# A change to a kernel

A Trainium2 kernel in raw Bass. Each change is traced through the code before it is run; then its result is given, and at the end why.

## The inputs

From the reference program:

~~~python
D_MODEL = 1024
BATCH = 1
SEQ = 128
DEPTH = 2
DEC_BATCH = 1
DEC_SEQ = 256
PAST_LEN = 128
GRID_W = 64
N_EVEN = (DEPTH + 1) // 2
N_ODD = DEPTH // 2
D_A = D_MODEL // 2
D_B = D_MODEL // 2
B_GROUPS = 4
CHUNK = 128
D_EVEN_IN = 3 * D_A + 2 * D_B
D_C = D_MODEL // 4
C_GROUPS = 4
C_GW = D_C // C_GROUPS
N_HEADS = 12
QK_NOPE = 64
QK_ROPE = 32
V_DIM = 64
Q_LORA = 384
KV_LORA = 256
D_ODD_IN = D_C + Q_LORA + KV_LORA + QK_ROPE
ROPE_BASE = 10000.0
Q_BLOCK = 128
N_GROUPS_MOE = 4
EXPERTS_PER_GROUP = 4
N_EXPERTS = N_GROUPS_MOE * EXPERTS_PER_GROUP
TOP_K = 2
D_EXPERT = 256
EPS = 1e-6
MOD_SCALE = 0.5
kernel_name = "hybrid_diffusion_prefix_step"
~~~

The reference program's inputs, by name, type and shape:

~~~text
x_prompt: float32 [1, 128, 1024]
x_sample: float32 [1, 256, 1024]
cache_ckv: float32 [1, 1, 128, 256]
cache_kpe: float32 [1, 1, 128, 32]
c: float32 [1, 1024]
c_ctx: float32 [1024]
mod_w: float32 [2, 1024, 6144]
mod_b: float32 [2, 6144]
norm1_g: float32 [2, 1024]
norm2_g: float32 [2, 1024]
ev_w_in: float32 [1, 1024, 2560]
ev_conv_w: float32 [1, 3, 512]
ev_sgu_norm_g: float32 [1, 512]
ev_sgu_w: float32 [1, 4, 128, 128]
ev_sgu_b: float32 [1, 4, 128]
ev_w_out: float32 [1, 1024, 1024]
od_w_in: float32 [1, 1024, 928]
od_q_norm_g: float32 [1, 384]
od_w_uq: float32 [1, 384, 1152]
od_kv_norm_g: float32 [1, 256]
od_w_ukv: float32 [1, 256, 1536]
od_w_out: float32 [1, 1024, 1024]
moe_wg: float32 [2, 1024, 4]
moe_bg: float32 [2, 4]
moe_we: float32 [2, 1024, 4, 4]
moe_be: float32 [2, 4, 4]
moe_w1: float32 [2, 16, 1024, 256]
moe_w3: float32 [2, 16, 1024, 256]
moe_w2: float32 [2, 16, 256, 1024]
final_norm_g: float32 [1024]
~~~

## The kernel

This version passes the check below. Parts that the changes do not touch are left out, as marked.

~~~python
from contextlib import ExitStack
# ... lines 2 to 7 stand in the diff
P = 128
D = 1024
DC = D // P
TILES = 3
T = TILES * P
# ... lines 13 to 16 left out
QL, KVL, DCF = 384, 256, 256
Z_Q, Z_KV, Z_PE, Z_END = DCF, DCF + QL, DCF + QL + KVL, DCF + QL + KVL + ROPE
# ... lines 19 to 29 stand in the diff
            ev_w_in, ev_conv_w, ev_sgu_norm_g, ev_sgu_w, ev_sgu_b, ev_w_out, od_w_in, od_q_norm_g,
# ... lines 31 to 38 stand in the diff
                sems[name] = ctx.enter_context(nc.semaphore(name))
# ... lines 40 to 50 stand in the diff
        xn = sb("xn", [P, TILES, D])
        yT = sb("yT", [P, DC, T])
# ... lines 53 to 59 stand in the diff
        gcol = sb("gcol", [P, 2, 2, DC])
        minus_half = sb("minus_half", [P, 1])
        ss = sb("ss", [P, 2 * TILES])
        rstd = sb("rstd", [P, 2 * TILES])
        convw = sb("convw", [P, 3, 4])
        sgug = sb("sgug", [P, 4])
        qg = sb("qg", [P, 3])
# ... lines 67 to 78 stand in the diff
        pr = scratch(1920, 384)
        cv = scratch(2304, 384)
        sguw = scratch(2688, 512).rearrange("p (g n) -> p g n", g=4)
        sguT = scratch(3200, 512).rearrange("p (g n) -> p g n", g=4)
# ... lines 83 to 97 left out
        psum_of = scratch(9828, 3, OB)
        pinv = scratch(9832, 3, OB)
        ktmp = scratch(9840, 64, OB).rearrange("p (k n) -> p k n", k=4)
        qnT = hT[:, 0:3, :]
# ... lines 102 to 111 stand in the diff
        def probs(t):
            return pr_s[:, (0, P, P + T)[t]:(P, P + T, P + 2 * T)[t]]
# ... lines 114 to 124 stand in the diff
            cursor[0] = s0 + n
# ... lines 126 to 132 stand in the diff
            loads.append((s0, src, shape, waits))
        def mod_items(l, i, limit=NSLOT):
# ... lines 135 to 137 left out
                     (DC, 512), ("mod_mm", 3 * l + i + 1), limit)
        def expert_places(l):
# ... lines 140 to 146 stand in the diff
            s0 = landed[name][0]
            return pool[:, s0 * SLOT:s0 * SLOT + a * b].rearrange("p (a b) -> p a b", a=a)
        mod_items(0, 0)
        for name, at, used in (("v", 2048, ("v_mm", 3)), ("gate_c", 512, ("conv_mm", 4)), ("xa", 1024, ("conv_mm", 4)),
# ... lines 151 to 157 left out
        places = [expert_places(0)]
# ... lines 159 to 172 left out
        def arrived(eng, name):
            s0, value = landed[name]
            eng.wait_ge(S(f"slot{s0}"), value)
        class Chain:
            def __init__(self, eng, name):
                self.eng, self.sem, self.n, self.turn, self.per = eng, S(name), 0, None, 0
            def link(self, ins):
                self.n += 1
                ins.then_inc(self.sem, 1)
                self.eng.wait_ge(self.sem, self.n if self.turn is None else self.turn * self.per + self.n)
# ... lines 183 to 187 left out
        def norm_columns(l, w):
            i, v = ((0, 0), (1, 1))[w]
# ... lines 190 to 205 stand in the diff
                s, w = 3 * u + k, (moe_w1, moe_w3, moe_w2)[k]
                sp.dma_start(pool[:, s * SLOT:(s + 1) * SLOT],
                             w[l, bass.ds(e, 1)].rearrange("a (p c) n -> p (a c n)", p=P)).then_inc(S(f"slot{s}"), 16)
            def experts(l):
# ... lines 210 to 229 stand in the diff
            for n in range(split, len(loads)):
# ... lines 231 to 233 left out
        def _(gps):
# ... lines 235 to 240 stand in the diff
                gps.wait_ge(S(name + "_ss"), n)
# ... lines 242 to 253 stand in the diff
                root("qc", t + 1, t, QL)
# ... lines 255 to 260 stand in the diff
        def _(act):
            a_ = nc.scalar
            ch = Chain(act, "act_chain")
            def row(src, n):
# ... lines 265 to 272 left out
            for dst, src in early:
                act.dma_start(dst, src).then_inc(S("early"), 16)
# ... lines 275 to 291 left out
            for dst, src in late:
                act.dma_start(dst, src).then_inc(S("late"), 16)
# ... lines 294 to 296 left out
            def squares(name, ready, dst, src, out):
                act.wait_ge(S(ready[0]), ready[1])
                a_.activation(dst, src, ACT.Square, accum_out=out).then_inc(S(name + "_ss"), 1)
# ... lines 300 to 311 left out
            def router_exps(l):
                act.wait_ge(*L(l, "gdiff", 1))
# ... lines 314 to 336 stand in the diff
                    a_.activation(ga[:, n // 2, (n % 2) * 512:(n % 2 + 1) * 512], ps[:, 6 + n % 2, :], ACT.Copy) \
# ... lines 338 to 340 left out
            a_.activation(cs32[:, :, 0:2], condraw[:, :, :].rearrange("p r c -> p c r"), ACT.Silu).then_inc(S("cs32"), 1)
            norm_squares("early", 16 * N_EARLY)
            norm_evacuate(0, 0)
            for t in range(TILES):
# ... lines 345 to 350 stand in the diff
            act.wait_ge(S("sgu_tr"), 1)
            a_.activation(sguT, ps[:, 1, :].rearrange("p (g n) -> p g n", g=4), ACT.Copy).then_inc(S("sguT"), 1)
# ... lines 353 to 358 stand in the diff
            norm_squares("x2", 0)
            norm_evacuate(1, 0)
            for t in range(TILES):
                act.wait_ge(S("z_mm"), 2 * t + 2)
                ch.link(a_.activation(z[:, t, 512:Z_END], ps[:, 2 * t + 1, 0:Z_END - 512], ACT.Copy))
                act.sem_inc(S("z_high"), 1)
# ... lines 365 to 369 left out
            for cc in range(3):
                act.wait_ge(S("qn_tr"), cc + 1)
                a_.activation(qnT[:, cc, :], ps[:, cc, 0:T], ACT.Copy, scale=qg[:, cc:cc + 1]).then_inc(S("qnT"), 1)
# ... lines 373 to 377 left out
            for h in range(NH):
                act.wait_ge(S("k_mm"), h + 1)
                a_.activation(kT[0:NOPE, h % 2, :], ps[0:NOPE, 0, :], ACT.Copy).then_inc(S("kT"), 1)
                act.wait_ge(S("nmax"), h + 1)
                for t in range(TILES):
                    s_ap, p_ap = scores(t), probs(t)
                    ins = a_.activation(p_ap, s_ap, ACT.Exp, bias=nmax[:, t:t + 1], scale=SCALE,
                                        accum_out=psum_of[:, t:t + 1])
                ins.then_inc(S("probs"), 1)
# ... lines 387 to 392 stand in the diff
            gate_rows(1, 1)
            norm_squares("x2", TILES)
# ... lines 395 to 401 left out
        def _(dve):
            v_ = nc.vector
            ch = Chain(dve, "dve_chain")
            link = ch.link
            def mod_round(l, i):
# ... lines 407 to 409 left out
                v_.tensor_tensor(mrow[l][:, i, :], ps[:, 7, :], mrow[l][:, i, :], ALU.add).then_inc(S("mod_row"), 1)
                dve.wait_ge(*L(3 * l + i, "mod_cmm", 1))
                link(v_.tensor_copy(modcol[l][:, i].rearrange("p c v r -> p (c v r)"), ps[:, 6, 0:4 * DC]))
                dve.sem_inc(S("mod_col"), 1)
# ... lines 414 to 418 left out
            def normalise(k):
                for t in range(TILES):
                    dve.wait_ge(*L(k, "norm_root", t + 1))
                    v_.tensor_scalar(xn[:, t, :], x[:, t, :], rstd[:, t:t + 1], None, ALU.mult).then_inc(S("norm_xn"), 1)
# ... lines 423 to 431 left out
            def project_out(l):
                dve.wait_ge(*L(2 * l + 0, "gate_rows", 4))
                for t in range(TILES):
# ... lines 435 to 438 left out
                    v_.tensor_tensor(x[:, t, :], x[:, t, :], xn[:, t, :], ALU.add).then_inc(S("x1"), 1)
            def first_of(dst, values, top):
                b = (P, TILES, 4)
                link(v_.tensor_tensor(R["cand"], values, top.broadcast_to(b), ALU.is_equal))
                link(v_.tensor_tensor(R["cand"], R["cand"], first.broadcast_to(b), ALU.mult))
                link(v_.tensor_reduce(R["cmax"], R["cand"], AX, ALU.max))
# ... lines 445 to 450 stand in the diff
                glog, elog = R["logits"][:, :, 0:NG], R["logits"][:, :, NG:].rearrange("p t (g e) -> p t g e", g=NG)
                link(v_.tensor_reduce(R["gmax"], glog, AX, ALU.max))
                v_.tensor_tensor(R["gdiff"], glog, R["gmax"].broadcast_to(b), ALU.subtract).then_inc(S("gdiff"), 1)
# ... lines 454 to 460 left out
                v_.tensor_tensor(R["ediff"], R["top2"], R["top1"], ALU.subtract).then_inc(S("ediff"), 1)
                first_of(R["hot2"], R["rest"], R["top2"])
                dve.wait_ge(*L(l, "gexp", 1))
                link(v_.tensor_reduce(R["gsum"], R["gexp"], AX, ALU.add))
                dve.wait_ge(*L(l, "eexp", 1))
# ... lines 466 to 501 stand in the diff
            norm_evacuate(0, 0)
            for t in range(TILES):
                dve.wait_ge(S("v_root"), t + 1)
                v_.tensor_scalar(vn[:, t, :], ps[:, t, :], rstd[:, 3 + t:4 + t], None, ALU.mult).then_inc(S("vn"), 1)
            dve.wait_ge(S("late"), 16 * (N_LATE + 4))
            for j in range(4):
# ... lines 508 to 512 left out
                dve.sem_inc(S("gated"), 1)
# ... lines 514 to 519 left out
                v_.tensor_tensor(yT[:, j, :], cv, ps[:, b2, 0:T], ALU.mult).then_inc(S("y_conv"), 1)
            for g in range(4):
# ... lines 522 to 527 left out
                dve.sem_inc(S("y_sgu"), 1)
            mod_round(0, 1)
            project_out(0)
# ... lines 531 to 537 stand in the diff
            normalise(2)
# ... lines 539 to 542 left out
            for t in range(TILES):
                dve.wait_ge(S("qc_root"), t + 1)
                v_.tensor_scalar(z[:, t, Z_Q:Z_KV], z[:, t, Z_Q:Z_KV], rstd[:, t:t + 1], None, ALU.mult).then_inc(S("qn"), 1)
# ... lines 546 to 548 left out
            def rotate(dst, src, t, tmp):
                shape = tuple(src.shape[:-2]) + (8,)
# ... lines 551 to 570 left out
            dve.sem_inc(S("kpe"), 1)
# ... lines 572 to 602 left out
            dve.sem_inc(S("q_rot"), 1)
            for kt in range(4):
                dve.wait_ge(S("v2_mm"), kt + 1)
                v_.tensor_copy(vv[:, kt, :], bank2((6, 3)[kt % 2], NH * VD)).then_inc(S("vv"), 1)
            def head_probs_out(h):
# ... lines 608 to 612 left out
                v_.tensor_copy(prT, bank2(4, 7 * P)).then_inc(S("pT"), 1)
            def head_out(h):
                dve.wait_ge(S("o_mm"), h + 1)
                v_.tensor_tensor(o[:, :, h * VD:(h + 1) * VD], ps[:, 6 + h % 2, 0:3 * VD].rearrange("p (t n) -> p t n", t=3),
                                 pinv.unsqueeze(2).broadcast_to((P, 3, VD)), ALU.mult).then_inc(S("o_out"), 1)
            dve.wait_ge(S("new_kv"), 32)
            for h in range(NH):
                dve.wait_ge(S("qT_tr"), h + 1)
                v_.tensor_copy(qT[0:QH, h % 2, :], ps[0:QH, 1, 0:T]).then_inc(S("qT"), 1)
# ... lines 622 to 627 left out
                v_.tensor_scalar(nmax, nmax, -SCALE, None, ALU.mult).then_inc(S("nmax"), 1)
# ... lines 629 to 633 left out
            for t in range(TILES):
                dve.wait_ge(S("o_tr"), t + 1)
                v_.tensor_copy(yT[:, 2:DC, t * P:(t + 1) * P], bank2(2 * t, 6 * P).rearrange("p (k n) -> p k n", k=6)) \
                    .then_inc(S("y_att"), 1)
            project_out(1)
# ... lines 639 to 645 stand in the diff
            for t in range(TILES):
                dve.wait_ge(*L(4, "norm_root", t + 1))
                v_.scalar_tensor_tensor(xn[:, t, :], x[:, t, :], rstd[:, t:t + 1], finalg, ALU.mult, ALU.mult) \
                    .then_inc(S("y"), 1)
        @block.tensor
        def _(pe):
            mm, tr = nc.tensor.matmul, nc.tensor.transpose
# ... lines 653 to 673 left out
            def wait_hT(l, w, n=TILES):
                pe.wait_ge(*L(2 * l + w, "norm_hT_act", n))
                pe.wait_ge(*L(2 * l + w, "norm_hT_dve", n))
            def gate_rows(l, k):
                i, v = ((1, 0), (2, 1))[k]
                for n in range(4):
                    r, half = n // 2, n % 2
                    if n >= 2:
                        pe.wait_ge(*L(2 * l + k, "gate_rows", n - 1))
                    at = 64 * v + 32 * half + r
                    mm(ps[:, 6 + n % 2, :], ident[:, at:at + 1].broadcast_to((P, P)), mrow[l][:, i, :], start=True, stop=True) \
                        .then_inc(S("gate_rows_mm"), 1)
            def project_out(l, parts):
                for t in range(TILES):
                    for n in range(2):
                        for k in range(DC):
                            ins = mm(ps[:, 2 * t + n, :], yT[:, k, t * P:(t + 1) * P],
                                     weight(parts[k // 4], 4, D)[:, k % 4, n * 512:n * 512 + 512], start=k == 0, stop=k == DC - 1)
# ... lines 692 to 748 stand in the diff
            wait_hT(0, 0)
# ... lines 750 to 773 left out
            for g in range(4):
                bs, bu = (1, 4)[g % 2], (2, 3)[g % 2]
# ... lines 776 to 793 left out
            pe.wait_ge(*L(0, "gate_rows", 4))
# ... lines 795 to 801 stand in the diff
            mod_round(1, 0)
# ... lines 803 to 831 left out
            for cc in range(2):
                for kt in range(4):
                    src = ckv[:, cc::2] if kt == 1 else z[:, (0, None, 1, 2)[kt], Z_KV + cc:Z_PE:2]
# ... lines 835 to 924 left out
            pe.wait_ge(*L(2, "gate_rows", 4))
# ... lines 926 to 932 stand in the diff
    import numpy as np
    out = np.zeros((P, C_END), np.float64)
    out[:, C_ID:C_ID + P] = np.eye(P)
    p = np.arange(P)
    gw = DCF // 4
    for at, n, tiles in ((C_CS1, P, 1), (C_CS2, 2 * P, 2)):
# ... lines 939 to 949 left out
    for t in range(2):
        tok = t * P + p
        for k, pos in enumerate((tok // GRID_W, tok % GRID_W)):
# ... lines 953 to 959 stand in the diff
       "od_w_uq", "od_kv_norm_g", "od_w_ukv", "od_w_out", "moe_wg", "moe_bg", "moe_we", "moe_be", "moe_w1",
       "moe_w3", "moe_w2", "final_norm_g"]
OUTS = [(1, P, D), (1, 2 * P, D), (1, 1, P, KVL), (1, 1, P, ROPE)]
# ... lines 963 to 974 left out
    for i, shape in enumerate(OUTS):
# ... lines 976 to 979 left out
~~~

## The check

Each version is built for the chip and then run in the instruction-level simulator with its race detector on. The run must end, and the outputs must be finite and agree with the reference within bounds. A version can fail by a data race, a semaphore race, a deadlock, NaN or inf, wrong values, a read of memory that it has not written, or a refusal by the build. The simulator fills memory that was never written with NaN and refuses most reads of bytes that still belong to an earlier tile.

## Change 1, to the kernel above

~~~diff
--- before.py
+++ after.py
@@ -2,6 +2,7 @@
 import concourse.bass as bass
 from concourse import mybir
 F32 = mybir.dt.float32
+I32 = mybir.dt.int32
 ALU = mybir.AluOpType
 ACT = mybir.ActivationFunctionType
 AX = mybir.AxisListType.X
@@ -19,11 +20,16 @@
 NE, NG, EPG, DE = 16, 4, 4, 256
 SLOT = 2048
 NSLOT = 12
-UNROLL = 4
-TURNS = NE // UNROLL
+HALF = P // 2
+PAIRS = NE // 2
+UNROLL = 2
+TURNS = PAIRS // UNROLL
+STEPS = PAIRS + (2 * T - PAIRS) // HALF + 1
+T_CUM, T_ALL, T_ROUNDS, T_END = 0, 8, 9, 17
 SCALE = float(QH) ** -0.5
 NEG = -3.0e38
-C_ID, C_CS1, C_CS2, C_CC, C_COS, C_SIN, C_FIRST, C_END = 0, 128, 384, 1408, 1664, 1696, 1728, 1732
+C_ID, C_CS1, C_CS2, C_CC, C_COS, C_SIN, C_FIRST = 0, 128, 384, 1408, 1664, 1696, 1728
+C_TRI, C_IOTA, C_TOK, C_HALF, C_ONE, C_END = 1732, 1860, 1988, 1991, 2007, 2008
 def cond_of(tile):
     return 0 if tile == 0 else 1
 def program(nc, x_prompt, x_sample, cache_ckv, cache_kpe, c, c_ctx, mod_w, mod_b, norm1_g, norm2_g,
@@ -31,8 +37,8 @@
             od_w_uq, od_kv_norm_g, od_w_ukv, od_w_out, moe_wg, moe_bg, moe_we, moe_be, moe_w1,
             moe_w3, moe_w2, final_norm_g, consts, y_prompt, y_sample, new_ckv, new_kpe):
     with ExitStack() as ctx:
-        def sb(name, shape):
-            return ctx.enter_context(nc.sbuf_tensor(name, shape, F32))
+        def sb(name, shape, dtype=F32):
+            return ctx.enter_context(nc.sbuf_tensor(name, shape, dtype))
         sems = {}
         def S(name):
             if name not in sems:
@@ -40,11 +46,12 @@
             return sems[name]
         TIMES = dict(mod_mm=1, mod_row=1, mod_cmm=1, mod_col=1, norm_root=3, norm_xn=3, norm_tr=3, norm_hT_act=3,
                      norm_hT_dve=3, norm_cols=1, gate_rows=4, gate_rows_mm=4, out_mm=6, x1=3, x2=3, router_mm=1,
-                     gdiff=1, gexp=1, ediff=1, eexp=1, up_mm=48, silu=48, hid=50, hid_tr=48, hidT=50, down_mm=48, acc=50)
+                     gdiff=1, gexp=1, ediff=1, eexp=1, h_tr=3, h_act=3, h_dve=3, mask=1, rank_mm=1, table=1, onehot=1,
+                     meta_mm=1, meta=1, pairs_done=1, y_rows=6 * 16)
         def L(k, name, n):
             return S(name), TIMES[name] * k + n
         RING = NSLOT * SLOT
-        pool = sb("pool", [P, RING + 8192])
+        pool = sb("pool", [P, RING + 8112])
         SCR = RING
         x = sb("x", [P, TILES, D])
         hT = sb("hT", [P, DC, T])
@@ -53,7 +60,6 @@
         mrow = [sb(f"mrow{l}", [P, 3, 512]) for l in range(2)]
         ga = sb("ga", [P, 2, D])
         cst = sb("cst", [P, C_END])
-        condraw = sb("condraw", [P, 2, DC])
         cs32 = sb("cs32", [P, DC, 32])
         modcol = [sb(f"modcol{l}", [P, 3, DC, 2, 2]) for l in range(2)]
         scg = [sb(f"scg{l}", [P, 2, DC, 2]) for l in range(2)]
@@ -67,12 +73,16 @@
         wg = sb("wg", [P, 2, DC, NG])
         we = sb("we", [P, 2, DC, NE])
         rb = sb("rb", [P, 2, NG + NE])
-        gates = sb("gates", [P, TILES, NE])
-        rt = sb("rt", [P, 240])
+        idx = sb("idx", [P, STEPS], I32)
+        idx_now = sb("idx_now", [P, 1], I32)
+        slot_of = sb("slot_of", [P, 2 * TILES], I32)
+        table = sb("table", [P, 2, T_END], I32)
+        h_rows = nc.dram_tensor("h_rows", (T, D), F32, kind="Internal").ap()
+        y_rows = nc.dram_tensor("y_rows", (STEPS * P, D), F32, kind="Internal").ap()
         ps = ctx.enter_context(nc.psum_tensor("ps", [P, 8, 512], F32))
         ident = cst[:, C_ID:C_ID + P]
         def scratch(at, n, base=SCR):
-            assert base + at + n <= RING + 8192
+            assert base + at + n <= RING + 8112
             return pool[:, base + at:base + at + n]
         vn = scratch(0, 1536).rearrange("p (t n) -> p t n", t=3)
         gcs = scratch(1536, 384)
@@ -102,10 +112,17 @@
         kvT = hT[:, 3:6, :].rearrange("p a b -> p (a b)")[:, 0:1024].rearrange("p (c n) -> p c n", c=2)
         fmid = [hT[:, :, :].rearrange("p a b -> p (a b)")[:, 2304:3072].rearrange("p (k n) -> p k n", k=2), qT]
         vv = xn[:, :, :].rearrange("p a b -> p (a b)").rearrange("p (t n) -> p t n", t=4)
-        acc = scratch(0, 3072).rearrange("p (t n) -> p t n", t=3)
-        sil = scratch(3072, 512).rearrange("p (b n) -> p b n", b=2)
-        hid = scratch(3584, 512).rearrange("p (b n) -> p b n", b=2)
-        hidT = scratch(4096, 512).rearrange("p (b c n) -> p b c n", b=2, c=2)
+        xg = scratch(0, D)
+        hTe = scratch(D, D)
+        ys = scratch(2 * D, D)
+        sil = scratch(3072, DE)
+        hid = scratch(3328, DE)
+        hidT = scratch(3584, DE).rearrange("p (c n) -> p c n", c=2)
+        condraw = scratch(5900, 2 * DC).rearrange("p (r c) -> p r c", r=2)
+        zeros = scratch(4608, D)
+        rt = scratch(3840, 1800)
+        gate_in = scratch(5700, STEPS)
+        yg = [yT[:, :, :].rearrange("p a b -> p (a b)"), scratch(0, 3 * D)]
         finalg = scratch(6144, 1024)
         def scores(t):
             return (ps[:, 2, 0:P], ps[:, 2, P:512], ps[:, 3, 0:T])[t]
@@ -114,11 +131,18 @@
         R, at = {}, 0
         for name, n in (("logits", 20), ("gmax", 1), ("gdiff", 4), ("gexp", 4), ("cand", 4), ("cmax", 1), ("ghot", 4),
                         ("esel4", 16), ("esel", 4), ("top1", 1), ("hot1", 4), ("rest", 4), ("top2", 1), ("ediff", 1),
-                        ("hot2", 4), ("eexp", 1), ("gsum", 1), ("den", 1), ("w1", 1), ("w2", 1)):
+                        ("hot2", 4), ("eexp", 1), ("gsum", 1), ("den", 1), ("w1", 1), ("w2", 1), ("weights", 2),
+                        ("hot", 32), ("mask", 16), ("prod", 32), ("rank", 2), ("before", 2), ("half", 2), ("round", 2),
+                        ("step", 2), ("place", 2), ("row", 2), ("steps_hot", 2 * STEPS), ("steps_rhs", 4 * STEPS)):
             R[name] = rt[:, at:at + TILES * n].rearrange("p (t n) -> p t n", t=TILES)
             at += TILES * n
+        assert at + 6 * P <= 1800
+        place_hot = rt[:, at:at + 6 * P].rearrange("p (t k n) -> p t k n", t=TILES, k=2)
         R["esel4"] = R["esel4"].rearrange("p t (g e) -> p t g e", g=NG)
-        first = cst[:, C_FIRST:C_END].unsqueeze(1)
+        hot = R["hot"].rearrange("p t (k n) -> p t k n", k=2)
+        prod = R["prod"].rearrange("p t (k n) -> p t k n", k=2)
+        pairs = scratch(5740, 5 * PAIRS).rearrange("p (m q) -> p m q", m=5)
+        first = cst[:, C_FIRST:C_TRI].unsqueeze(1)
         landed, loads, owner, count, cursor = {}, [], {}, [0] * NSLOT, [0]
         def item(name, n, src, shape, used, limit=NSLOT):
             s0 = cursor[0] if cursor[0] + n <= limit else 0
@@ -126,7 +150,7 @@
             waits = {}
             for s in range(s0, s0 + n):
                 if s in owner:
-                    waits[owner[s][0]] = max(waits.get(owner[s][0], 0), owner[s][1])
+                    waits[owner[s][:-1]] = max(waits.get(owner[s][:-1], 0), owner[s][-1])
                 owner[s] = used
             count[s0] += 1
             landed[name] = (s0, 16 * count[s0])
@@ -140,7 +164,7 @@
             waits, before = [owner.get(s) for s in range(NSLOT)], list(count)
             for s in range(NSLOT):
                 count[s] += TURNS
-                owner[s] = ("down_mm", TILES * NE * (l + 1))
+                owner[s] = ("pair", l, T_CUM + PAIRS - 1 if s < NSLOT // 2 else T_ALL)
             cursor[0] = 0
             return waits, before
         def weight(name, a, b):
@@ -190,16 +214,26 @@
             return (lambda c, r: scg[l][:, w, c, r:r + 1]), (lambda c, r: modcol[l][:, i, c, v, r:r + 1])
         def bank2(b, n):
             return ps[:, b:b + 2, :].rearrange("p b n -> p (b n)")[:, 0:n]
+        def token_half(t, half):
+            return xn[:, t, half * 512:half * 512 + 512]
         N_EARLY, N_LATE = 9, 17
         HT_ACT = 4
-        STEPS = TILES * UNROLL
         block = ctx.enter_context(nc.Block())
         @block.sync
         def _(sp):
+            def steps_until(l, entry):
+                return sp.value_load(table[0:1, l, entry], min_val=1, max_val=STEPS)
+            def wait_used(key, v):
+                if key[0] == "pair":
+                    sp.wait_ge(*L(key[1], "table", 1))
+                    sp.wait_ge(S(f"L{key[1]}_down_mm"), steps_until(key[1], slice(v, v + 1)))
+                    sp.nop()
+                else:
+                    sp.wait_ge(S(key[0]), v)
             def load(n):
                 s0, src, (a, b), waits = loads[n]
                 for k, v in waits.items():
-                    sp.wait_ge(S(k), v)
+                    wait_used(k, v)
                 sp.dma_start(pool[:, s0 * SLOT:s0 * SLOT + a * b].rearrange("p (a b) -> p a b", a=a), src) \
                     .then_inc(S(f"slot{s0}"), 16)
             def expert_load(l, k, e, u):
@@ -210,20 +244,24 @@
                 waited = {}
                 for s in range(NSLOT):
                     if places[l][0][s]:
-                        k, v = places[l][0][s]
-                        if waited.get(k, 0) < v:
-                            sp.wait_ge(S(k), v)
-                            waited[k] = v
+                        *k, v = places[l][0][s]
+                        if waited.get(tuple(k), 0) < v:
+                            wait_used(k, v)
+                            waited[tuple(k)] = v
                     expert_load(l, s % 3, s // 3, s // 3)
+                sp.wait_ge(*L(l, "table", 1))
                 with sp.Fori(1, TURNS) as i:
                     for u in range(UNROLL):
-                        sp.wait_ge(*L(l, "up_mm", i * STEPS + (TILES * (u + 1) - STEPS)))
+                        steps = steps_until(l, bass.ds(i * UNROLL + (u + 1 - UNROLL), 1))
+                        sp.wait_ge(S(f"L{l}_up_mm"), steps)
                         sp.nop()
-                        expert_load(l, 0, i * UNROLL + u, u)
-                        expert_load(l, 1, i * UNROLL + u, u)
-                        sp.wait_ge(*L(l, "down_mm", i * STEPS + (TILES * (u + 1) - STEPS)))
+                        for e in range(2):
+                            expert_load(l, 0, i * 2 * UNROLL + (2 * u + e), 2 * u + e)
+                            expert_load(l, 1, i * 2 * UNROLL + (2 * u + e), 2 * u + e)
+                        sp.wait_ge(S(f"L{l}_down_mm"), steps)
                         sp.nop()
-                        expert_load(l, 2, i * UNROLL + u, u)
+                        for e in range(2):
+                            expert_load(l, 2, i * 2 * UNROLL + (2 * u + e), 2 * u + e)
             for n in range(split):
                 load(n)
             experts(0)
@@ -235,6 +273,7 @@
             for l in range(2):
                 nc.gpsimd.memset(mrow[l][:, :, :], 0.0).then_inc(S("rows_zero"), 1)
             nc.gpsimd.memset(cs32[:, :, :], 0.0).then_inc(S("cs32_zero"), 1)
+            nc.gpsimd.memset(zeros, 0.0).then_inc(S("zeros"), 1)
             ch = Chain(gps, "gps_chain")
             ch.link(nc.gpsimd.memset(minus_half[:, :], -0.5))
             def root(name, n, at, width):
@@ -242,12 +281,38 @@
                 ch.link(nc.gpsimd.tensor_scalar(rstd[:, at:at + 1], ss[:, at:at + 1], 1.0 / width, EPS, ALU.mult, ALU.add))
                 nc.gpsimd.tensor_tensor(rstd[:, at:at + 1], rstd[:, at:at + 1], minus_half[:, :], ALU.pow) \
                     .then_inc(S(name + "_root"), 1)
+            def tokens_in_out(l):
+                def gather(index):
+                    nc.gpsimd.indirect_dma_start(out=xg, out_offset=None, in_=h_rows[:, :],
+                                                 in_offset=bass.IndirectOffsetOnAxis(ap=index, axis=0)) \
+                        .then_inc(S(f"L{l}_gathered"), 16)
+                gps.wait_ge(*L(l, "meta", 1))
+                gps.wait_ge(S(f"L{l}_stored"), 16)
+                gather(idx[:, 0:1])
+                n = gps.value_load(table[0:1, l, T_ALL:T_ALL + 1], min_val=PAIRS, max_val=STEPS - 1)
+                with gps.Fori(1, n + 1) as j:
+                    gps.wait_ge(S(f"L{l}_x_tr"), j)
+                    gps.nop()
+                    nc.gpsimd.tensor_copy(idx_now[:, :], idx[:, bass.ds(j, 1)]).then_inc(S(f"L{l}_idx_now"), 1)
+                    gps.wait_ge(*L(l, "meta", 1))
+                    gps.wait_ge(S(f"L{l}_idx_now"), j)
+                    gather(idx_now[:, 0:1])
+                stores = gps.snap(n * 16 + 16)
+                gps.wait_ge(S("rows_written"), 16)
+                gps.wait_ge(S(f"L{l}_stored"), stores)
+                for t in range(TILES):
+                    for k in range(2):
+                        nc.gpsimd.indirect_dma_start(out=yg[k][:, t * D:(t + 1) * D], out_offset=None, in_=y_rows[:, :],
+                                                     in_offset=bass.IndirectOffsetOnAxis(
+                                                         ap=slot_of[:, 2 * t + k:2 * t + k + 1], axis=0)) \
+                            .then_inc(S("y_rows"), 16)
             for t in range(TILES):
                 root("norm", t + 1, t, D)
             for t in range(TILES):
                 root("v", t + 1, 3 + t, 512)
             for t in range(TILES):
                 root("norm", TILES + t + 1, t, D)
+            tokens_in_out(0)
             for t in range(TILES):
                 root("norm", 2 * TILES + t + 1, t, D)
             for t in range(TILES):
@@ -255,6 +320,7 @@
                 root("kvc", t + 1, 3 + t, KVL)
             for t in range(TILES):
                 root("norm", 3 * TILES + t + 1, t, D)
+            tokens_in_out(1)
             for t in range(TILES):
                 root("norm", 4 * TILES + t + 1, t, D)
         @block.scalar
@@ -314,23 +380,30 @@
                 a_.activation(R["gexp"], R["gdiff"], ACT.Exp).then_inc(S("gexp"), 1)
                 act.wait_ge(*L(l, "ediff", 1))
                 a_.activation(R["eexp"], R["ediff"], ACT.Exp).then_inc(S("eexp"), 1)
+            def by_tokens(l):
+                for t in range(TILES):
+                    act.wait_ge(*L(l, "h_tr", t + 1))
+                    a_.activation(token_half(t, 0), ps[:, 2 * t, :], ACT.Copy) \
+                        .then_inc(S("h_act"), 1)
+                act.wait_ge(*L(l, "h_act", 3))
+                act.wait_ge(*L(l, "h_dve", 3))
+                act.dma_start(h_rows.rearrange("(t p) d -> p t d", p=P), xn[:, :, :]).then_inc(S(f"L{l}_stored"), 16)
             def experts(l):
-                def silu(n, b):
-                    act.wait_ge(*L(l, "up_mm", n + 1))
-                    a_.activation(sil[:, b, :], ps[:, b, 0:DE], ACT.Silu).then_inc(S("silu"), 1)
-                def hidT_copy(n, b):
-                    act.wait_ge(*L(l, "hid_tr", n + 1))
-                    a_.activation(hidT[:, b], ps[:, 2 + b, 0:DE].rearrange("p (c n) -> p c n", c=2), ACT.Copy) \
-                        .then_inc(S("hidT"), 1)
-                act.wait_ge(*L(l, "eexp", 1))
-                for _ in range(2):
-                    act.sem_inc(S("hidT"), 1)
-                with act.Fori(0, TURNS) as i:
-                    for s in range(STEPS):
-                        silu(i * STEPS + s, s % 2)
-                        if s:
-                            hidT_copy(i * STEPS + s - 1, (s - 1) % 2)
-                    hidT_copy(i * STEPS + STEPS - 1, (STEPS - 1) % 2)
+                def turned_tokens(j):
+                    act.wait_ge(S(f"L{l}_x_tr"), j + 1)
+                    a_.activation(hTe[:, 0:512], ps[:, 2, :], ACT.Copy).then_inc(S(f"L{l}_hTe_act"), 1)
+                turned_tokens(0)
+                n = act.value_load(table[0:1, l, T_ALL:T_ALL + 1], min_val=PAIRS, max_val=STEPS - 1)
+                with act.Fori(0, n) as j:
+                    act.wait_ge(S(f"L{l}_up_mm"), j + 1)
+                    a_.activation(sil, ps[:, 0, 0:DE], ACT.Silu).then_inc(S(f"L{l}_silu"), 1)
+                    turned_tokens(j + 1)
+                    act.wait_ge(S(f"L{l}_hid_tr"), j + 1)
+                    a_.activation(hidT, ps[:, 1, 0:DE].rearrange("p (c n) -> p c n", c=2), ACT.Copy) \
+                        .then_inc(S(f"L{l}_hidT"), 1)
+                    act.wait_ge(S(f"L{l}_ys"), j + 2)
+                    act.nop()
+                    act.dma_start(y_rows[bass.ds(j * P, P), :], ys).then_inc(S(f"L{l}_stored"), 16)
             def gate_rows(l, k):
                 for n in range(4):
                     act.wait_ge(*L(2 * l + k, "gate_rows_mm", n + 1))
@@ -345,6 +418,10 @@
                 squares("v", ("v_mm", t + 1), vn[:, t, :], ps[:, t, :], ss[:, 3 + t:4 + t])
             for j in range(4):
                 act.wait_ge(S("conv_mm"), j + 1)
+                if j == 0:
+                    act.wait_ge(S("zeros"), 1)
+                    act.dma_start(y_rows[PAIRS * P:, :].rearrange("(s p) d -> p s d", p=P),
+                                  zeros.unsqueeze(1).broadcast_to((P, STEPS - PAIRS, D))).then_inc(S("rows_written"), 16)
                 if j:
                     act.wait_ge(S("gated"), j)
                 a_.activation(gcs, ps[:, (3, 6)[j % 2], 0:T], ACT.Copy).then_inc(S("gate_c"), 1)
@@ -353,6 +430,7 @@
             gate_rows(0, 0)
             norm_squares("x1", 0)
             norm_evacuate(0, 1)
+            by_tokens(0)
             router_exps(0)
             experts(0)
             gate_rows(0, 1)
@@ -387,6 +465,7 @@
             gate_rows(1, 0)
             norm_squares("x1", TILES)
             norm_evacuate(1, 1)
+            by_tokens(1)
             router_exps(1)
             experts(1)
             act.dma_start(finalg, row(final_norm_g, D)).then_inc(S("finalg"), 16)
@@ -445,6 +524,7 @@
                 link(v_.tensor_tensor(dst, R["cand"], R["cmax"].broadcast_to(b), ALU.is_equal))
             def router(l):
                 b, b44 = (P, TILES, 4), (P, TILES, 4, 4)
+                dve.wait_ge(S("rows_written"), 16)
                 dve.wait_ge(*L(l, "router_mm", 1))
                 link(v_.tensor_tensor(R["logits"], ps[:, 6, 0:TILES * 20].rearrange("p (t n) -> p t n", t=TILES),
                                       rb[:, l, :].unsqueeze(1).broadcast_to((P, TILES, 20)), ALU.add))
@@ -466,36 +546,87 @@
                 link(v_.scalar_tensor_tensor(R["den"], R["eexp"], 1.0, R["gsum"], ALU.add, ALU.mult))
                 link(v_.reciprocal(R["w1"], R["den"]))
                 link(v_.tensor_tensor(R["w2"], R["w1"], R["eexp"], ALU.mult))
-                link(v_.tensor_tensor(R["hot1"], R["hot1"], R["w1"].broadcast_to(b), ALU.mult))
-                link(v_.tensor_tensor(R["hot2"], R["hot2"], R["w2"].broadcast_to(b), ALU.mult))
-                link(v_.tensor_tensor(R["hot1"], R["hot1"], R["hot2"], ALU.add))
-                link(v_.tensor_tensor(gates[:, :, :].rearrange("p t (g e) -> p t g e", g=NG),
-                                      R["ghot"].unsqueeze(3).broadcast_to(b44),
-                                      R["hot1"].unsqueeze(2).broadcast_to(b44), ALU.mult))
+                link(v_.tensor_copy(R["weights"][:, :, 0:1], R["w1"]))
+                link(v_.tensor_copy(R["weights"][:, :, 1:2], R["w2"]))
+            def place_tokens(l):
+                b44, b2n = (P, TILES, 4, 4), (P, TILES, 2, NE)
+                for k, name in enumerate(("hot1", "hot2")):
+                    link(v_.tensor_tensor(hot[:, :, k].rearrange("p t (g e) -> p t g e", g=NG),
+                                          R["ghot"].unsqueeze(3).broadcast_to(b44), R[name].unsqueeze(2).broadcast_to(b44), ALU.mult))
+                v_.tensor_tensor(R["mask"], hot[:, :, 0], hot[:, :, 1], ALU.add).then_inc(S("mask"), 1)
+                dve.wait_ge(*L(l, "rank_mm", 1))
+                most, rounds, s1, s2, s3 = (pairs[:, m, :] for m in range(5))
+                link(v_.tensor_reduce(most, ps[:, 7, 48:64].rearrange("p (q e) -> p q e", e=2), AX, ALU.max))
+                link(v_.tensor_scalar(rounds, most, float(HALF), 1.0, ALU.is_gt, ALU.add))
+                for m in range(2, T // HALF):
+                    link(v_.scalar_tensor_tensor(rounds, most, float(m * HALF), rounds, ALU.is_gt, ALU.add))
+                for src, dst, d in ((rounds, s1, 1), (s1, s2, 2), (s2, s3, 4)):
+                    v_.tensor_copy(dst[:, 0:d], src[:, 0:d])
+                    link(v_.tensor_tensor(dst[:, d:], src[:, d:], src[:, 0:PAIRS - d], ALU.add))
+                link(v_.tensor_tensor(s1, s3, rounds, ALU.subtract))
+                v_.tensor_copy(table[:, l, T_CUM:T_CUM + PAIRS], s1)
+                v_.tensor_copy(table[:, l, T_ROUNDS:T_END], rounds)
+                v_.tensor_copy(table[:, l, T_ALL:T_ALL + 1], s3[:, PAIRS - 1:PAIRS]).then_inc(S("table"), 1)
+                for name, of in (("rank", ps[:, 7, 0:48].rearrange("p (t n) -> p t n", t=TILES).unsqueeze(2).broadcast_to(b2n)),
+                                 ("half", cst[:, C_HALF:C_HALF + NE].unsqueeze(1).unsqueeze(1).broadcast_to(b2n))):
+                    link(v_.tensor_tensor(prod, hot, of, ALU.mult))
+                    link(v_.tensor_reduce(R[name], prod, AX, ALU.add))
+                for e in range(2):
+                    link(v_.tensor_tensor(prod.rearrange("p t k (q e) -> p t k q e", e=2)[:, :, :, :, e].rearrange("p t k q -> p (t k) q"),
+                                          hot.rearrange("p t k (q e) -> p t k q e", e=2)[:, :, :, :, e].rearrange("p t k q -> p (t k) q"),
+                                          s1.unsqueeze(1).broadcast_to((P, 2 * TILES, PAIRS)), ALU.mult))
+                link(v_.tensor_reduce(R["before"], prod, AX, ALU.add))
+                link(v_.tensor_scalar(R["round"], R["rank"], float(HALF), None, ALU.is_ge))
+                for m in range(2, T // HALF):
+                    link(v_.scalar_tensor_tensor(R["round"], R["rank"], float(m * HALF), R["round"], ALU.is_ge, ALU.add))
+                link(v_.tensor_tensor(R["step"], R["before"], R["round"], ALU.add))
+                link(v_.scalar_tensor_tensor(R["place"], R["round"], -float(HALF), R["rank"], ALU.mult, ALU.add))
+                link(v_.tensor_tensor(R["place"], R["place"], R["half"], ALU.add))
+                link(v_.scalar_tensor_tensor(R["row"], R["step"], float(P), R["place"], ALU.mult, ALU.add))
+                v_.tensor_copy(slot_of[:, :].rearrange("p (t k) -> p t k", k=2), R["row"])
+                link(v_.tensor_tensor(place_hot, cst[:, C_IOTA:C_IOTA + P].unsqueeze(1).unsqueeze(1).broadcast_to((P, TILES, 2, P)),
+                                      R["place"].unsqueeze(3).broadcast_to((P, TILES, 2, P)), ALU.is_equal))
+                bs = (P, TILES, 2, STEPS)
+                steps_hot = R["steps_hot"].rearrange("p t (k n) -> p t k n", k=2)
+                rhs = R["steps_rhs"].rearrange("p t (v k n) -> p t v k n", v=2, k=2)
+                link(v_.tensor_tensor(steps_hot, cst[:, C_IOTA:C_IOTA + STEPS].unsqueeze(1).unsqueeze(1).broadcast_to(bs),
+                                      R["step"].unsqueeze(3).broadcast_to(bs), ALU.is_equal))
+                link(v_.tensor_tensor(rhs[:, :, 0], steps_hot,
+                                      cst[:, C_TOK:C_TOK + TILES].unsqueeze(2).unsqueeze(3).broadcast_to(bs), ALU.mult))
+                v_.tensor_tensor(rhs[:, :, 1], steps_hot, R["weights"].unsqueeze(3).broadcast_to(bs), ALU.mult) \
+                    .then_inc(S("onehot"), 1)
+                dve.wait_ge(*L(l, "meta_mm", 1))
+                v_.tensor_copy(idx[:, :], ps[:, 6, 0:STEPS])
+                link(v_.tensor_copy(gate_in, ps[:, 6, STEPS:2 * STEPS]))
+                dve.sem_inc(S("meta"), 1)
+            def by_tokens(l):
+                for t in range(TILES):
+                    dve.wait_ge(*L(l, "h_tr", t + 1))
+                    v_.tensor_copy(token_half(t, 1), ps[:, 2 * t + 1, :]) \
+                        .then_inc(S("h_dve"), 1)
             def experts(l):
-                link(v_.memset(acc, 0.0))
-                for _ in range(2):
-                    dve.sem_inc(S("hid"), 1)
-                    dve.sem_inc(S("acc"), 1)
-                def gated_hidden(n, e, t, b):
-                    dve.wait_ge(*L(l, "silu", n + 1))
-                    v_.scalar_tensor_tensor(hid[:, b, :], ps[:, b, DE:2 * DE], gates[:, t, bass.ds(e, 1)], sil[:, b, :],
-                                            ALU.mult, ALU.mult).then_inc(S("hid"), 1)
-                def accumulate(n, t, b):
-                    dve.wait_ge(*L(l, "down_mm", n + 1))
-                    v_.tensor_tensor(acc[:, t, :], bank2(4 + 2 * b, D), acc[:, t, :], ALU.add).then_inc(S("acc"), 1)
-                with dve.Fori(0, TURNS) as i:
-                    for s in range(STEPS):
-                        gated_hidden(i * STEPS + s, i * UNROLL + s // TILES, s % TILES, s % 2)
-                        if s >= 2:
-                            accumulate(i * STEPS + s - 2, (s - 2) % TILES, s % 2)
-                    for s in (STEPS - 2, STEPS - 1):
-                        accumulate(i * STEPS + s, s % TILES, s % 2)
+                def turned_tokens(j):
+                    dve.wait_ge(S(f"L{l}_x_tr"), j + 1)
+                    v_.tensor_copy(hTe[:, 512:D], ps[:, 3, :]).then_inc(S(f"L{l}_hTe_dve"), 1)
+                turned_tokens(0)
+                dve.sem_inc(S(f"L{l}_ys"), 1)
+                n = dve.value_load(table[0:1, l, T_ALL:T_ALL + 1], min_val=PAIRS, max_val=STEPS - 1)
+                with dve.Fori(0, n) as j:
+                    dve.wait_ge(S(f"L{l}_silu"), j + 1)
+                    v_.scalar_tensor_tensor(hid, ps[:, 0, DE:2 * DE], gate_in[:, bass.ds(j, 1)], sil, ALU.mult, ALU.mult) \
+                        .then_inc(S(f"L{l}_hid"), 1)
+                    turned_tokens(j + 1)
+                    dve.wait_ge(S(f"L{l}_down_mm"), j + 1)
+                    dve.wait_ge(S(f"L{l}_stored"), j * 16 + 16)
+                    v_.tensor_copy(ys, bank2(4, D)).then_inc(S(f"L{l}_ys"), 1)
             def experts_out(l):
                 dve.wait_ge(*L(2 * l + 1, "gate_rows", 4))
-                for t in range(TILES):
-                    link(v_.tensor_tensor(acc[:, t, :], acc[:, t, :], ga[:, cond_of(t), :], ALU.mult))
-                    v_.tensor_tensor(x[:, t, :], x[:, t, :], acc[:, t, :], ALU.add).then_inc(S("x2"), 1)
+                dve.wait_ge(*L(l, "y_rows", 6 * 16))
+                for t in range(TILES):
+                    a, b = (yg[k][:, t * D:(t + 1) * D] for k in range(2))
+                    link(v_.tensor_tensor(a, a, b, ALU.add))
+                    link(v_.tensor_tensor(a, a, ga[:, cond_of(t), :], ALU.mult))
+                    v_.tensor_tensor(x[:, t, :], x[:, t, :], a, ALU.add).then_inc(S("x2"), 1)
             dve.wait_ge(S("early"), 16 * N_EARLY)
             normalise(0)
             mod_round(0, 0)
@@ -531,7 +662,9 @@
             mod_round(0, 2)
             normalise(1)
             norm_evacuate(0, 1)
+            by_tokens(0)
             router(0)
+            place_tokens(0)
             experts(0)
             experts_out(0)
             mod_round(1, 0)
@@ -639,7 +772,9 @@
             mod_round(1, 2)
             normalise(3)
             norm_evacuate(1, 1)
+            by_tokens(1)
             router(1)
+            place_tokens(1)
             experts(1)
             experts_out(1)
             dve.wait_ge(S("finalg"), 16)
@@ -692,57 +827,79 @@
                         ins.then_inc(S("out_mm"), 1)
             def router(l):
                 pe.wait_ge(S("late"), 16 * (N_LATE + 4))
-                wait_hT(l, 1)
                 for t in range(TILES):
                     for at, w, n in ((0, wg, NG), (NG, we, NE)):
                         for cc in range(DC):
                             ins = mm(ps[:, 6, 20 * t + at:20 * t + at + n], hT[:, cc, t * P:(t + 1) * P], w[:, l, cc, :],
                                      start=cc == 0, stop=cc == DC - 1)
                 ins.then_inc(S("router_mm"), 1)
+            def by_tokens(l):
+                for t in range(TILES):
+                    wait_hT(l, 1, t + 1)
+                    for cc in range(DC):
+                        ins = tr(bank2(2 * t, D)[:, cc * P:(cc + 1) * P], hT[:, cc, t * P:(t + 1) * P], ident)
+                    ins.then_inc(S("h_tr"), 1)
+            def place_tokens(l):
+                pe.wait_ge(*L(l, "mask", 1))
+                ones = cst[:, C_ONE:C_ONE + 1].broadcast_to((P, P))
+                for t in range(TILES + 1):
+                    for s in range(min(t + 1, TILES)):
+                        ins = mm(ps[:, 7, NE * t:NE * (t + 1)], cst[:, C_TRI:C_TRI + P] if s == t else ones, R["mask"][:, s, :],
+                                 start=s == 0, stop=s == min(t, TILES - 1))
+                ins.then_inc(S("rank_mm"), 1)
+                pe.wait_ge(*L(l, "onehot", 1))
+                rhs = R["steps_rhs"].rearrange("p t (v k n) -> p t v k n", v=2, k=2)
+                for t in range(TILES):
+                    for k in range(2):
+                        ins = mm(ps[:, 6, 0:2 * STEPS], place_hot[:, t, k, :], rhs[:, t, :, k, :],
+                                 start=(t, k) == (0, 0), stop=(t, k) == (TILES - 1, 1))
+                ins.then_inc(S("meta_mm"), 1)
             def experts(l):
                 before = places[l][1]
-                def arrived_expert(i, s):
-                    pe.wait_ge(S(f"slot{s}"), i * 16 + 16 * (before[s] + 1))
-                def up(i, s):
-                    u, t, b = s // TILES, s % TILES, s % 2
-                    if t == 0:
-                        arrived_expert(i, 3 * u)
-                        arrived_expert(i, 3 * u + 1)
-                    w13 = pool[:, 3 * u * SLOT:(3 * u + 2) * SLOT].rearrange("p (k c n) -> p k c n", k=2, c=DC)
-                    pe.wait_ge(*L(l, "hid", i * STEPS + s + 1))
+                def turn_tokens(j):
+                    pe.wait_ge(S(f"L{l}_gathered"), j * 16 + 16)
                     for cc in range(DC):
-                        ins = mm(ps[:, b, :], hT[:, cc, t * P:(t + 1) * P], w13[:, :, cc, :], start=cc == 0, stop=cc == DC - 1)
-                    ins.then_inc(S("up_mm"), 1)
-                def turn_hidden(i, s):
-                    b = s % 2
-                    pe.wait_ge(*L(l, "hid", i * STEPS + s + 3))
-                    pe.wait_ge(*L(l, "hidT", i * STEPS + s + 1))
+                        ins = tr(bank2(2, D)[:, cc * P:(cc + 1) * P], xg[:, cc * P:(cc + 1) * P], ident)
+                    ins.then_inc(S(f"L{l}_x_tr"), 1)
+                def step(j, u):
+                    w13 = [pool[:, 3 * (2 * u + e) * SLOT:(3 * (2 * u + e) + 2) * SLOT]
+                           .rearrange("p (k c n) -> p k c n", k=2, c=DC) for e in range(2)]
+                    w2 = [pool[:, (3 * (2 * u + e) + 2) * SLOT:3 * (2 * u + e + 1) * SLOT]
+                          .rearrange("p (c n) -> p c n", c=2) for e in range(2)]
+                    halves = [slice(e * HALF, (e + 1) * HALF) for e in range(2)]
+                    pe.wait_ge(S(f"L{l}_hTe_act"), j + 1)
+                    pe.wait_ge(S(f"L{l}_hTe_dve"), j + 1)
+                    for cc in range(DC):
+                        for e, m in enumerate(halves):
+                            ins = mm(ps[m, 0, :], hTe.rearrange("p (c n) -> p c n", c=DC)[:, cc, m], w13[e][:, :, cc, :],
+                                     start=cc == 0, stop=cc == DC - 1)
+                    ins.then_inc(S(f"L{l}_up_mm"), 1)
+                    turn_tokens(j + 1)
+                    pe.wait_ge(S(f"L{l}_hid"), j + 1)
                     for cc in range(2):
-                        ins = tr(ps[:, 2 + b, cc * P:(cc + 1) * P], hid[:, b, cc::2], ident)
-                    ins.then_inc(S("hid_tr"), 1)
-                def down(i, s):
-                    u, t, b = s // TILES, s % TILES, s % 2
-                    if t == 0:
-                        arrived_expert(i, 3 * u + 2)
-                    w2 = pool[:, (3 * u + 2) * SLOT:(3 * u + 3) * SLOT].rearrange("p (c n) -> p c n", c=2)
-                    pe.wait_ge(*L(l, "hidT", i * STEPS + s + 3))
-                    pe.wait_ge(*L(l, "acc", i * STEPS + s + 1))
+                        ins = tr(ps[:, 1, cc * P:(cc + 1) * P], hid[:, cc::2], ident)
+                    ins.then_inc(S(f"L{l}_hid_tr"), 1)
+                    pe.wait_ge(S(f"L{l}_hidT"), j + 1)
+                    pe.wait_ge(S(f"L{l}_ys"), j + 1)
                     for n in range(2):
                         for cc in range(2):
-                            ins = mm(ps[:, 4 + 2 * b + n, :], hidT[:, b, cc, :], w2[:, cc, n * 512:n * 512 + 512],
-                                     start=cc == 0, stop=cc == 1)
-                    ins.then_inc(S("down_mm"), 1)
+                            for e, m in enumerate(halves):
+                                ins = mm(ps[m, 4 + n, :], hidT[:, cc, m], w2[e][:, cc, n * 512:n * 512 + 512],
+                                         start=cc == 0, stop=cc == 1)
+                    ins.then_inc(S(f"L{l}_down_mm"), 1)
+                turn_tokens(0)
                 with pe.Fori(0, TURNS) as i:
-                    for s in range(STEPS):
-                        up(i, s)
-                        if s >= 1:
-                            turn_hidden(i, s - 1)
-                        if s >= 2:
-                            down(i, s - 2)
-                    turn_hidden(i, STEPS - 1)
-                    down(i, STEPS - 2)
-                    down(i, STEPS - 1)
-                pe.wait_ge(*L(l, "acc", TILES * NE + 2))
+                    for u in range(UNROLL):
+                        for s in range(6 * u, 6 * u + 6):
+                            pe.wait_ge(S(f"slot{s}"), i * 16 + 16 * (before[s] + 1))
+                        pe.nop()
+                        so_far = pe.value_load(table[0:1, l, bass.ds(i * UNROLL + (T_CUM + u), 1)], min_val=0, max_val=STEPS)
+                        rounds = pe.value_load(table[0:1, l, bass.ds(i * UNROLL + (T_ROUNDS + u), 1)], min_val=1, max_val=T // HALF)
+                        with pe.Fori(0, rounds) as r:
+                            step(so_far + r, u)
+                n = pe.value_load(table[0:1, l, T_ALL:T_ALL + 1], min_val=PAIRS, max_val=STEPS)
+                pe.wait_ge(S(f"L{l}_ys"), n + 1)
+                pe.nop()
             pe.wait_ge(S("cs32"), 1)
             mod_round(0, 0)
             norm_transposes(0, 0)
@@ -795,7 +952,9 @@
             mod_round(0, 2)
             norm_transposes(0, 1)
             pe.wait_ge(*L(2, "mod_col", 1))
+            by_tokens(0)
             router(0)
+            place_tokens(0)
             experts(0)
             gate_rows(0, 1)
             pe.wait_ge(*L(1, "gate_rows", 4))
@@ -926,7 +1085,9 @@
             mod_round(1, 2)
             norm_transposes(1, 1)
             pe.wait_ge(*L(5, "mod_col", 1))
+            by_tokens(1)
             router(1)
+            place_tokens(1)
             experts(1)
             gate_rows(1, 1)
 def constants():
@@ -953,7 +1114,12 @@
             ang = (pos.astype(np.float32)[:, None] * inv[None, :]).astype(np.float32)
             out[:, C_COS + 16 * t + 8 * k:C_COS + 16 * t + 8 * k + 8] = np.cos(ang)
             out[:, C_SIN + 16 * t + 8 * k:C_SIN + 16 * t + 8 * k + 8] = np.sin(ang)
-    out[:, C_FIRST:C_END] = np.arange(4, 0, -1)
+    out[:, C_FIRST:C_TRI] = np.arange(4, 0, -1)
+    out[:, C_TRI:C_IOTA] = p[:, None] < p[None, :]
+    out[:, C_IOTA:C_TOK] = p
+    out[:, C_TOK:C_HALF] = p[:, None] + P * np.arange(TILES)
+    out[:, C_HALF:C_ONE] = HALF * (np.arange(NE) % 2)
+    out[:, C_ONE] = 1
     return out.astype(np.float32)
 INS = ["x_prompt", "x_sample", "cache_ckv", "cache_kpe", "c", "c_ctx", "mod_w", "mod_b", "norm1_g", "norm2_g",
        "ev_w_in", "ev_conv_w", "ev_sgu_norm_g", "ev_sgu_w", "ev_sgu_b", "ev_w_out", "od_w_in", "od_q_norm_g",
~~~

### Trace

1. Hunks in order.
 - Constants: PAIRS=8, UNROLL=2, TURNS=4, STEPS=8+760//64+1=20; `table` layout 0..7, 8, 9..16; new constant columns up to 2008.
 - Semaphore counts `TIMES`; `pool` shrinks by 80 floats; `condraw`, `rt`, `zeros`, `gate_in`, `pairs` become scratch; `idx`, `idx_now`, `slot_of`, `table` (int32) and DRAM `h_rows`, `y_rows` are added.
 - Ring owners become `("pair", l, entry)`; the sync queue waits on counts read from `table`.
 - GpSimd: `tokens_in_out`, gathers by index.
 - ScalarE: `by_tokens`, new `experts`, zero store of `y_rows`.
 - VectorE: `place_tokens`, new `experts`, `experts_out`.
 - TensorE: `by_tokens`, rank and meta matmuls in banks 7 and 6, half-array up/down matmuls in banks 0, 4, 5.

2. Does SBUF fit? All `sb` tensors are printed. New sum in floats: pool 32688; x, hT, xn, yT 12288; mrow 3072; ga 2048; cst 2008; cs32 256; modcol 192; scg 64; gcol 32; six small ones 32; wg, we, rb 360; new ints 61. That is 53101, or 212404 bytes. Before: +80−276+48+240+16−61 = +47 floats, 212592 bytes, which built. Rounding each tensor to 32 bytes adds under 200 bytes and the new sum stays below the old one padded alike. Closed.

3. Do the scratch pieces overlap? xg 0..1024, hTe ..2048, ys ..3072, sil ..3328, hid ..3584, hidT ..3840, rt 3840..5640, gate_in 5700..5720, pairs 5740..5780, condraw 5900..5916. The R names sum to 294×3=882, plus 768 for `place_hot`: 1650 ≤ 1800. `zeros` 4608..5632 lies in rt, but the router starts with `dve.wait_ge(S("rows_written"), 16)`, after the zero store has read it. The printed layer-0 scratch ends at 3712; lines 83 to 97 are left out.

4. Bounds on steps. Rounds per pair are 1 plus one for each of 64,128,...,320 exceeded, hence 1..6. The sum is at most 8+760//64=19=STEPS−1, so `idx[:, n]` for the extra gather exists. Unused places sum to index 0 and gate 0, a valid row. `y_rows` rows of steps n..19 are zeroed; steps 0..7 always run because each pair has at least one round.

5. The prefix sums: rounds→s1 (d=1)→s2 (2)→s3 (4), inclusive; then `s1 = s3 - rounds`, exclusive. Entry 0 is 0, entry 7 is the start of pair 7, entry 8 the total. The unlinked `tensor_copy` heads are followed by a linked operation, whose wait covers the earlier one on VectorE's strict FIFO.

6. Ranking. TRI[k,m]=k<m gives the count of earlier tokens; t=3 sums all three masks with ones into columns 48..63. Groups in bank 7 are opened one after another, so a start only clears bits of finished columns. `row = 128*(before+round) + rank − 64*round + half`, matching the halves written by `ps[m, ...]`. Meta sums one-hots in fp32: bank 6, 40 columns, after the logits were read (onehot follows on VectorE). Bank 7's earlier `mod_mm` result is read before mod_col, which TensorE awaits.

7. Feature order. hT[:,cc] is transposed into columns cc*128.., stored in `h_rows`, gathered, and transposed back to hTe[cc]; the weights keep their order. `hid[:, cc::2]` is as before.

8. Ring reuse. Turn i=1, u=0: entry 1·2+(0+1−2)=1, the end of pair 0; u=1: entry 2. i=3, u=1: entry 6, the end of pair 5, whose slots pair 7 takes. Final owners: slots 0..5 at entry 7 (pair 6 ended), 6..11 at entry 8. The keys `[:-1]` and `*k, v` keep name-only tuples working. Each slot is loaded four times per layer, as `count += TURNS` says, and TensorE waits `i*16+16*(before+1)`.

9. Step j=0. Gather 0 gives gathered=16; x_tr=1; ScalarE and VectorE fill hTe; up waits both at 1. `turn_tokens(1)` waits 32, and gather 1 needs x_tr≥1: met. silu, hid, hid_tr, hidT run; down waits ys≥1, met by `dve.sem_inc`; VectorE copies ys with stored≥16, then ys=2 and ScalarE stores, stored=32. Step 7 needs ys≥8, stored≥128: the h store plus seven y stores. Last step n−1: x_tr reaches n+1, gathers are n+1, and the final wait is stored=16n+16. No cycle.

10. Can buffers be overwritten early in that loop? hTe for j+1 is written after x_tr j+2, which TensorE issues behind up j; the Trainium skill (TensorE page) states matmuls complete in program order. xg: gather after x_tr. Banks 2,3: `turn_tokens(j+1)` follows the hTe waits at j+1. Bank 0: next up follows hid j+1. Bank 1: hidT wait. Banks 4,5: ys wait. idx_now: its earlier gather must be complete for x_tr to rise. One DMA is in flight per counted semaphore.

11. Two accumulation groups are open together in bank 0, one per half. The Trainium skill (PSUM page) says first_mm clears bits per bank and 32-partition quadrant, and that groups in different quadrants are independent; partitions 0..63 and 64..127 share none. Bank 4+n likewise.

12. Tail of a layer. Gathers into yg[1] (0..3072) cover xg, hTe and ys; the stored wait puts them behind the last ys store, which follows both final hTe copies. yg[0] is yT, last read by project_out. `experts_out` waits y_rows 96(l+1). TensorE waits ys n+1.

13. `by_tokens` writes banks 2t,2t+1 after hT tile t only. Whether norm transposes of later tiles use those banks lies in lines 653 to 673, left out; per-tile `norm_hT` counts fit the same bank pair per tile. xn is rewritten after h_tr, behind the norm transposes. Removed `wait_hT(l,1)` is covered by t=2's wait for 3.

14. Operands: gathers go from GpSimd, SBUF and DRAM only; VectorE operations have at most one PSUM input; 4-D shapes match the earlier `b44` ones. GpSimd never touches PSUM.

15. Nothing fails in the printed lines. The riskiest new access is hTe's rewrite during a step, closed by `act.wait_ge(S(f"L{l}_x_tr"), j + 1)` and its VectorE twin. Remaining doubt is in the hidden bank use and the builder's handling of dynamic bounds. The forecast is a pass.

Verdict before the run: it passes the check (chance of passing: 72 in 100).

### Result

The version passed the check.

## Why change 1 passed

A near version failed with a data race:

~~~text
RaceCondition: Single-core race (core 0)
WRITE(table) without proper synchronization with prior op READ(table) which is SP_sequencer instruction #161, but this WRITE is only synchronized with SP_sequencer instructions through #150.
Prior Instruction I-285 :  SP TensorLoad wait:S[table]>=1 out=[R[SP_tmp_load_table_284]] in=[dt.int32@table_set+8:[[17, 1], [1, 1]]] 
Current Instruction I-1876 : DVE TensorCopy out=[dt.int32@table_set+8:[[17, 128], [1, 1]]] in=[dt.float32@pool_set+30355:[[32688, 128], [1, 1]]]  update:S[table]++1
~~~

From that version to this one (the hunks that bear on the fault; 7 others are left out):

~~~diff
--- before.py
+++ after.py
@@ -78,5 +77,5 @@
         idx_now = sb("idx_now", [P, 1], I32)
         slot_of = sb("slot_of", [P, 2 * TILES], I32)
-        table = sb("table", [P, T_END], I32)
+        table = sb("table", [P, 2, T_END], I32)
         h_rows = nc.dram_tensor("h_rows", (T, D), F32, kind="Internal").ap()
         y_rows = nc.dram_tensor("y_rows", (STEPS * P, D), F32, kind="Internal").ap()
@@ -223,5 +223,5 @@
         def _(sp):
             def steps_until(l, entry):
-                return sp.value_load(table[0:1, entry], min_val=1, max_val=STEPS)
+                return sp.value_load(table[0:1, l, entry], min_val=1, max_val=STEPS)
             def wait_used(key, v):
                 if key[0] == "pair":
@@ -565,7 +565,7 @@
                     link(v_.tensor_tensor(dst[:, d:], src[:, d:], src[:, 0:PAIRS - d], ALU.add))
                 link(v_.tensor_tensor(s1, s3, rounds, ALU.subtract))
-                v_.tensor_copy(table[:, T_CUM:T_CUM + PAIRS], s1)
-                v_.tensor_copy(table[:, T_ROUNDS:T_END], rounds)
-                v_.tensor_copy(table[:, T_ALL:T_ALL + 1], s3[:, PAIRS - 1:PAIRS]).then_inc(S("table"), 1)
+                v_.tensor_copy(table[:, l, T_CUM:T_CUM + PAIRS], s1)
+                v_.tensor_copy(table[:, l, T_ROUNDS:T_END], rounds)
+                v_.tensor_copy(table[:, l, T_ALL:T_ALL + 1], s3[:, PAIRS - 1:PAIRS]).then_inc(S("table"), 1)
                 for name, of in (("rank", ps[:, 7, 0:48].rearrange("p (t n) -> p t n", t=TILES).unsqueeze(2).broadcast_to(b2n)),
                                  ("half", cst[:, C_HALF:C_HALF + NE].unsqueeze(1).unsqueeze(1).broadcast_to(b2n))):
~~~

The easiest place to break was `table`, which the whole run uses twice. The sync queue reads it ahead of ring loads: `wait_used` calls `steps_until` for owners such as `("pair", l, ... T_ALL)`. At least one of those reads is not ordered, directly or through the load behind it, by any semaphore that VectorE waits on before layer 1's `place_tokens`.

The near version had one row for both layers, `table = sb("table", [P, T_END], I32)`. Its message names the pair. I-285, the SP TensorLoad behind `S[table]>=1`, reads `table_set+8`, which is column `T_ALL`. I-1876, a VectorE TensorCopy, writes the same column from `pool_set+30355`, that is 24576+5779, the last column of `s3`. VectorE was ordered with SP only through #150, and the read is #161. The wait orders layer 0's write before the read; nothing orders the read before layer 1's write. That the read guards a ring load not yet consumed by then is likely.

The rule comes from the message: a write must be ordered after an earlier read of the same bytes. The passing version removes the shared bytes: `table = sb("table", [P, 2, T_END], I32)`, written as `table[:, l, ...]` and read as `table[0:1, l, entry]`. Each row is filled by one layer only, and its readers come after that layer's counts. What the near version would do on a chip is not run.

The trace in hindsight. The forecast was right, but the decisive risk was not examined. Step 8 follows the `("pair", l, entry)` owners and the entries 1, 2, 6, 7 and 8, yet never asks whether layer 1's write of `table` could overtake a layer 0 read. Step 15 ranks the rewrite of `hTe` as riskiest; the near run failed at `table` instead. Step 4's zeroed rows of steps n..19 hold for layer 0 only: the zero store runs once, so in layer 1 such rows may still hold layer 0's values, harmlessly, since `slot_of` names only steps below n. Recounted, 53101 floats, 294 values per tile, 1650 scratch floats, at most 19 steps and `stored` at 128 before step 7 all hold. Step 13 rested on left-out lines for the transposes' banks, and step 3 on left-out lines for scratch; the pass settles both for the simulator only, as it does the build's acceptance of the runtime bounds.

To carry over. When a change adds a small table that one engine writes once per layer and another engine's queue reads as runtime values, check that each read is ordered before the next layer's write, or that each layer has its own row.
